# A change to a kernel

A Trainium2 kernel in raw Bass. Each change is traced through the code before it is run; then its result is given, and at the end why.

## The inputs

From the reference program:

~~~python
D_MODEL = 1024
BATCH = 1
SEQ = 1024
DEPTH = 1
CHUNK = 64
D_MLSTM = D_MODEL // 2
D_POOL = D_MODEL - D_MLSTM
N_HEADS = 4
HEAD_DIM = D_MLSTM // N_HEADS
CONV_WIDTH = 4
POOL_WINDOWS = (2, 4, 8, 16)
N_POOL_GROUPS = len(POOL_WINDOWS)
POOL_GROUP_DIM = D_POOL // N_POOL_GROUPS
N_EXPERT_GROUPS = 4
EXPERTS_PER_GROUP = 8
N_EXPERTS = N_EXPERT_GROUPS * EXPERTS_PER_GROUP
TOP_K = 2
D_EXPERT = D_MODEL // 2
MOE_BLOCK = 128
EPS = 1e-6
COL_U = 0
COL_V = COL_U + D_MLSTM
COL_O = COL_V + D_MLSTM
COL_I = COL_O + D_MLSTM
COL_F = COL_I + N_HEADS
COL_P = COL_F + N_HEADS
IN_COLS = COL_P + D_POOL
N_MIXERS = 3
N_HEADS_2 = 16
HEAD_DIM_2 = D_MODEL // N_HEADS_2
Q_BLOCK = 128
SG_CHUNK = 128
SG_WIDTH = D_MODEL
SG_GROUPS = 8
SG_GROUP_DIM = SG_WIDTH // SG_GROUPS
CONV_WIDTH_2 = 31
D_FF = 4 * D_MODEL
N_A = (DEPTH + 2) // N_MIXERS
N_B = (DEPTH + 1) // N_MIXERS
N_C = DEPTH // N_MIXERS
_drawn_inputs = setup_inputs
def setup_inputs(seed=0):
    out = dict(first_inputs(seed))
    for name, value in second_inputs(seed + 1).items():
        if name != "x":
            out[name + "_2"] = value
    return out
def setup_inputs(seed=0):
    import zlib
    import numpy as np
    out = dict(_drawn_inputs(seed))
    spreads = {}
    factors = {'b_igate': 200.0,
     'mlstm_norm_g': 3.845,
     'b_pool': 3.77,
     'b_router_group': 4.393,
     'b_router_expert': 4.141,
     'final_g': 2.733,
     'norm_mix_2': 7.982,
     'fox_q_norm_2': 8.0,
     'fox_k_norm_2': 8.0,
     'norm_mlp_2': 8.0}
    for name, (base, spread) in spreads.items():
        noise = np.random.default_rng([zlib.crc32(name.encode()), seed]).standard_normal(out[name].shape)
        drawn = base * np.exp(spread * noise) if base else spread * noise
        out[name] = jnp.asarray(drawn.astype(out[name].dtype))
    for name, factor in factors.items():
        out[name] = (out[name] * factor).astype(out[name].dtype)
    return out
~~~

## The kernel

This version passes the check below. Parts that the changes do not touch are left out, as marked.

~~~python
from contextlib import ExitStack
import concourse.bass as bass
from concourse import mybir
F32 = mybir.dt.float32
F32R = mybir.dt.float32r
I32 = mybir.dt.int32
U32 = mybir.dt.uint32
BF16 = mybir.dt.bfloat16
ALU = mybir.AluOpType
ACT = mybir.ActivationFunctionType
X = mybir.AxisListType.X
P = 128
S = 1024
D = 1024
TT = S // P
KT = D // P
# ... lines 17 to 24 left out
NE = 32
EG = 4
EPG = NE // EG
NG = EG + NE
# ... lines 29 to 31 left out
MAXB = S * 2 // P + NE
HF = 16
DH = 64
PAIRS = HF // 2
FF = 4096
FB = FF // HALF
def build(nc, a, out):
    top = ExitStack()
    with top:
        def sbuf(ctx, name, shape, dt=F32):
            return ctx.enter_context(nc.sbuf_tensor(name, shape, dt))
# ... lines 43 to 52 left out
        psum = top.enter_context(nc.psum_tensor("psum", [P, 8, HALF], F32))
        bank = [psum[:, i, :] for i in range(8)]
# ... lines 55 to 79 left out
def mixer(nc, a, sbuf, sem, psum, bank, ident, ones, mhalf, mods, x1_dram, normed_dram, moe_dram, rows_dram, chosen):
# ... lines 81 to 85 left out
    with ExitStack() as ctx:
# ... lines 87 to 113 left out
        wr = sbuf(ctx, "w_router", [P, KT, NG])
        br = sbuf(ctx, "b_router", [1, NG])
# ... lines 116 to 138 left out
        s_ma, s_ms, s_me, s_mw = [sem("m_" + n) for n in ("acc", "sums", "row", "stored")]
        s_x = [sem(f"y_x{n}") for n in range(4)]
        s_sq, s_e, s_rs, s_sc, s_h, s_tr, s_hh, s_hl = [sem("y_" + n) for n in
            ("square", "eps", "rstd", "scaled", "h", "turned", "h_high", "h_low")]
# ... lines 143 to 148 left out
        r_z, r_abs, r_ln, r_ch, r_exp, r_st, r_tr, r_pk = [sem("g_" + n) for n in
            ("mask", "abs", "log", "chain", "exp", "stored", "turned", "columns")]
# ... lines 151 to 172 left out
        d_x, d_x1, d_xn = [[sem(f"d_{n}{u}") for u in range(2)] for n in ("x", "x1", "normed")]
# ... lines 174 to 177 left out
        c_den, c_rc, c_sq, c_se, c_rs, c_cf, c_hn, c_h, c_t1, c_y, c_bp = [sem("r_" + n) for n in
            ("den", "recip", "square", "eps", "rstd", "factor", "hn", "turned", "gated", "y", "skip")]
        n_x1, n_sq, n_e, n_rs, n_sc, n_xn, n_tr, n_ht, n_lg, n_lc, n_gain, n_ch = [sem("norm_" + n) for n in
            ("x1", "square", "eps", "rstd", "scaled", "normed", "turned", "hT", "logits", "copied", "gain", "choice")]
        tiles = ([("u", m, m * P) for m in range(HM)] + [("g", 0, 3 * DM)] + [("o", m, 2 * DM + m * P) for m in range(HM)] +
                 [("p", m, 3 * DM + 2 * HM + m * P) for m in range(HM)] + [("v", m, DM + m * P) for m in range(HM)])
        NT = len(tiles)
        first = {kind: [t[0] for t in tiles].index(kind) for kind in "ugpvo"}
        groups = [(0, 0), (1, 0), (0, 1), (1, 1)] + [(n, hf) for n in range(2, NT) for hf in range(2)]
# ... lines 187 to 189 left out
        quota = [8, 4, 4, 4, 4] + [7] * (NT - 5)
        until = [min(NP, sum(quota[:n + 1])) for n in range(NT)]
        summed_in = [max(2, next(n for n in range(NT) if until[n] >= KT * (b + 1)) + 1) for b in range(len(later))]
# ... lines 193 to 202 left out
        with nc.Block() as block:
            @block.sync
            def _(sp):
# ... lines 206 to 223 left out
                def piece(j):
                    b, k = divmod(j, KT)
# ... lines 226 to 260 left out
                for n in range(NT):
                    if n + 2 < NT:
                        weights(n + 2)
                    if n == 0:
# ... lines 265 to 270 left out
                        sp.dma_start(wr[:, :, EG:NG], a["w_router_expert"][0].rearrange("(p k) n -> p k n", k=KT)).then_inc(d_router, 16)
                        sp.dma_start(br[:, 0:EG], a["b_router_group"]).then_inc(d_router, 16)
                        sp.dma_start(br[:, EG:NG], a["b_router_expert"]).then_inc(d_router, 16)
# ... lines 274 to 293 left out
                sp.wait_ge(s_lo, NT - 1)
# ... lines 295 to 301 left out
                sp.wait_ge(s_lo, NT)
# ... lines 303 to 329 left out
            def _(pool):
# ... lines 331 to 342 left out
                for t in range(TT):
# ... lines 344 to 346 left out
                    pool.tensor_tensor(stat[:, t, 1:2], stat[:, t, 0:1], mhalf[:], ALU.pow).then_inc(s_rs, 1)
# ... lines 348 to 405 left out
                pool.wait_ge(ev, 2 * NT)
                for i in range(TT + 2):
# ... lines 408 to 410 left out
                    if n >= 0:
# ... lines 412 to 414 left out
                        pool.tensor_tensor(stat[:, n, 1:2], stat[:, n, 0:1], mhalf[:], ALU.pow).then_inc(n_rs, 1)
                    if i < TT:
# ... lines 417 to 423 left out
                        pool.tensor_tensor(cst[:, 4, :], cst[:, 3, :], mhalf[:].to_broadcast([P, HM]), ALU.pow).then_inc(c_rs, 1)
# ... lines 425 to 429 left out
            def _(act):
# ... lines 431 to 436 left out
                def square(t):
                    act.wait_ge(s_x[t % 4], 16 * (t // 4 + 1))
                    if t >= 1:
                        act.wait_ge(s_sq, t)
                    act.activation(sq[:], xr[:, t % 4, :], ACT.Square, accum_out=stat[:, t, 0:1]).then_inc(s_sq, 1)
# ... lines 442 to 451 left out
                def evac(n, hf):
# ... lines 453 to 463 left out
                    elif kind == "p":
                        ins = act.activation(pp[:, m, at], src, ACT.Copy)
                    elif kind == "o":
# ... lines 467 to 485 left out
                for t in range(4):
                    square(t)
# ... lines 488 to 491 left out
                for t in range(TT):
                    h_high(t)
                    if t + 4 < TT:
                        square(t + 4)
# ... lines 496 to 503 left out
                for n in range(2, NT):
# ... lines 505 to 507 left out
                    if n >= NT - 2:
                        for hf in range(2):
                            pool_out(2 * (n - NT + 2), hf)
                    evac(n, 0)
                    if n >= NT - 2:
                        for hf in range(2):
                            pool_out(2 * (n - NT + 2) + 1, hf)
                    evac(n, 1)
                    if n + 2 < NT:
# ... lines 517 to 551 left out
                act.wait_ge(mm, 2 * NT)
# ... lines 553 to 613 left out
            def _(dve):
# ... lines 615 to 624 left out
                def piece(j):
                    b, k = divmod(j, KT)
# ... lines 627 to 709 left out
                for n in range(NT):
# ... lines 711 to 718 left out
                    if n + 2 < NT:
# ... lines 720 to 753 left out
                dve.wait_ge(mm, 2 * NT)
                out_low(0)
                for i in range(TT + 3):
# ... lines 757 to 802 left out
                    if 0 <= lg < TT:
                        dve.wait_ge(n_lg, lg + 1)
                        dve.tensor_copy(gl8[:, lg, 0:EG], bank[7][:, 0:EG]).then_inc(n_lc, 1)
                        dve.tensor_copy(lg_row[:], bank[7][:, EG:NG]).then_inc(n_lc, 1)
# ... lines 807 to 851 left out
            def _(pe):
# ... lines 853 to 909 left out
                for n in range(2, NT):
                    pe.wait_ge(s_lo, n + 1)
                    for hf in range(2):
                        pe.wait_ge(ev, place[n - 2, hf])
                        product(n, hf)
                        if n >= NT - 3 and 0 <= 2 * (n - NT + 3) + hf - 1 < HM:
                            pool_product(2 * (n - NT + 3) + hf - 1)
# ... lines 917 to 947 left out
                def out_product(ks, mark):
                    for k in ks:
# ... lines 950 to 953 left out
                    if mark is not None:
# ... lines 955 to 959 left out
                pe.wait_ge(ev, 2 * NT)
                pe.wait_ge(s_sl, HM)
                for i in range(TT + 3):
# ... lines 963 to 989 left out
                    if 0 <= lg < TT:
# ... lines 991 to 993 left out
                        for k in range(KT):
                            pe.matmul(bank[7][:, 0:NG], hTt[:, k, :], wr[:, k, :], start=(k == 0), stop=False)
                        pe.matmul(bank[7][:, 0:NG], ones[0:1, :], br[:], start=False, stop=True).then_inc(n_lg, 1)
# ... lines 997 to 1036 left out
def moe(nc, a, sbuf, sem, psum, bank, ident, ones, mhalf, mods, x1_dram, normed_dram, moe_dram, x2_out, chosen):
    gl8, gm8, em8, oh, mem, io = chosen
    with ExitStack() as ctx:
# ... lines 1040 to 1042 left out
        slots = sbuf(ctx, "slots", [P, MAXB + 1], I32)
# ... lines 1044 to 1054 left out
        with ExitStack() as c2:
# ... lines 1056 to 1102 left out
            t_c, t_cm, t_rk, t_ch, t_bt, t_be, t_np, t_row, t_oh, t_sl, t_st, t_go, t_ex, t_x1, t_tob = [sem("t_" + n) for n in
                ("consts", "before_mask", "ranks", "chain", "experts_turned", "block_experts", "pairs", "rows", "onehots", "slots", "slots_ready", "gate_in", "exps", "residual", "block_tokens")]
# ... lines 1105 to 1133 left out
            with nc.Block() as block:
# ... lines 1135 to 1170 left out
                def _(pool):
# ... lines 1172 to 1182 left out
                    pool.memset(slots[:, MAXB:MAXB + 1], 0).then_inc(t_c, 1)
# ... lines 1184 to 1186 left out
                    for m in range(3):
# ... lines 1188 to 1190 left out
                        pool.tensor_copy(idx[:, m % 2:m % 2 + 1], slots[:, m:m + 1]).then_inc(s_ix, 1)
# ... lines 1192 to 1194 left out
                    def gather(n, u, left):
                        if left >= 2:
                            v = 1 - u
                            pool.wait_ge(s_tr, n + 2)
                            pool.tensor_copy(idx[:, v:v + 1], slots[:, bass.ds(n + 3, 1)]).then_inc(s_ix, 1)
# ... lines 1200 to 1207 left out
                def _(pe):
# ... lines 1209 to 1213 left out
                    def project(b, s, par):
                        w = (wh[:, par].rearrange("p (k n) -> p k n", k=KT), wl[:, par].rearrange("p (k n) -> p k n", k=KT))
                        for k in range(KT):
                            if k % 4 == 0:
                                pe.wait_ge(s_wl, s * 2 + (k // 4 + 1))
                            ins = split_mm(pe, b, (hTh[:, k, :], hTl[:, k, :]), (w[0][:, k, :], w[1][:, k, :]), k == 0, k == KT - 1)
                            if k % 4 == 3:
                                ins.then_inc(s_us, 1)
# ... lines 1222 to 1247 left out
                    project(bank[2], 0, 0)
                    project(bank[3], 1, 1)
# ... lines 1250 to 1254 left out
                    def products(n, u, left):
                        if left >= 1:
                            pe.wait_ge(s_hl, n + 2)
                            pe.wait_ge(s_gg, n + 1)
                            project(bank[2], gate_at(n + 1), u)
                            project(bank[3], up_at(n + 1), 1 - u)
# ... lines 1261 to 1323 left out
                def _(dve):
# ... lines 1325 to 1372 left out
                    dve.tensor_copy(slots[:, 0:MAXB], bank[3][:, 0:MAXB]).then_inc(t_sl, 1)
# ... lines 1374 to 1399 left out
        with ExitStack() as c2:
# ... lines 1401 to 1407 left out
            s_fg, s_a, s_b, s_m, s_y, s_sq, s_e, s_rs, s_o = [sem("e_" + n) for n in ("gain", "first", "second", "gated", "residual", "square", "eps", "rstd", "out")]
            s_g = [[sem(f"e_gather{k}{u}") for u in range(4)] for k in range(2)]
            s_st = [sem("e_store0"), sem("e_store1")]
            with nc.Block() as block:
                @block.sync
                def _(sp):
                    sp.dma_start(fg[:], a["final_g"].rearrange("(o n) -> o n", o=1).to_broadcast([P, D])).then_inc(s_fg, 16)
                    sp.dma_start(grow[:], mods[GATE_F:GATE_F + 1, :].to_broadcast([P, D])).then_inc(s_fg, 16)
                    for t in range(TT):
                        sp.wait_ge(s_o, t + 1)
# ... lines 1418 to 1421 left out
                def _(pool):
                    def root(t):
                        pool.wait_ge(s_sq, t + 1)
                        pool.tensor_scalar(stat[:, t, 0:1], stat[:, t, 0:1], 1.0 / D, EPS, ALU.mult, ALU.add).then_inc(s_e, 1)
                        pool.wait_ge(s_e, t + 1)
                        pool.tensor_tensor(stat[:, t, 1:2], stat[:, t, 0:1], mhalf[:], ALU.pow).then_inc(s_rs, 1)
                    for t in range(TT):
# ... lines 1429 to 1434 left out
                        if t >= 3:
                            root(t - 3)
                    for t in range(TT - 3, TT):
                        root(t)
                @block.scalar
                def _(act):
                    def square(t):
                        act.wait_ge(s_y, t + 1)
                        if t >= 1:
                            act.wait_ge(s_sq, t)
                        act.activation(sq[:], x1[:, t, :], ACT.Square, accum_out=stat[:, t, 0:1]).then_inc(s_sq, 1)
                    for t in range(TT):
# ... lines 1447 to 1450 left out
                        if t >= 1:
                            square(t - 1)
                    square(TT - 1)
                @block.vector
                def _(dve):
                    def close(t):
# ... lines 1457 to 1459 left out
                        dve.scalar_tensor_tensor(xo[:, t % 2, :], x1[:, t, :], stat[:, t, 1:2], fg[:], ALU.mult, ALU.mult).then_inc(s_o, 1)
# ... lines 1461 to 1479 left out
def norm_turn(nc, ctx, tag, sbuf, sem, psum, ident, mhalf, gain_row, mods, scale_at, shift_at, hTh, hTl, src, src_dram, ahead=None):
# ... lines 1481 to 1487 left out
    s_sq, s_e, s_rs, s_sc, s_xn, s_tr, s_hi, s_lo, s_rows, s_gain = [sem(tag + "_" + n) for n in
        ("square", "eps", "rstd", "scaled", "normed", "turned", "high", "low", "mod_rows", "gain")]
# ... lines 1490 to 1492 left out
    with nc.Block() as block:
        @block.sync
        def _(sp):
# ... lines 1496 to 1500 left out
            if src_dram is not None:
# ... lines 1502 to 1507 left out
        def _(act):
# ... lines 1509 to 1511 left out
            for t in range(TT):
                if src_dram is not None:
# ... lines 1514 to 1522 left out
        def _(pool):
            for t in range(TT):
# ... lines 1525 to 1527 left out
                pool.tensor_tensor(stat[:, t, 1:2], stat[:, t, 0:1], mhalf[:], ALU.pow).then_inc(s_rs, 1)
        @block.vector
        def _(dve):
            def normed(t):
                dve.wait_ge(s_rs, t + 1)
                if t >= 2:
                    dve.wait_ge(s_tr, t - 1)
                dve.scalar_tensor_tensor(xn[:, t % 2, :], src[:, t % ring, :], stat[:, t, 1:2], gain[:], ALU.mult, ALU.mult).then_inc(s_sc, 1)
                dve.wait_ge(s_sc, t + 1)
                dve.tensor_tensor(xn[:, t % 2, :], xn[:, t % 2, :], shift[:], ALU.add).then_inc(s_xn, 1)
# ... lines 1538 to 1543 left out
            normed(0)
            for t in range(TT):
                if t + 1 < TT:
                    normed(t + 1)
# ... lines 1548 to 1557 left out
def attention(nc, a, sbuf, sem, psum, bank, ident, ones, mhalf, mods, x2_dram, f_dram, o_dram):
    w_pk = a["fox_w_in_2"][0].rearrange("(p k) n -> p k n", k=KT)
    with ExitStack() as outer:
# ... lines 1561 to 1613 left out
        with ExitStack() as c2:
            W3 = 3 * P
            QUADS = TT // 2
            NG = PAIRS * 2 * QUADS
            NT = PAIRS * TT
            NB = NT // 2
# ... lines 1620 to 1639 left out
            mone = sbuf(c2, "minus_one", [P, 1])
            mn = sbuf(c2, "row_min", [P, 4])
            rs = sbuf(c2, "row_sum", [P, 4])
            rows = (slice(0, DH), slice(DH, P))
            s_gain, s_gn, s_c = sem("a_gain"), sem("a_gain_scaled"), sem("a_consts")
            s_w, s_wh, s_wl = sem("a_w_loaded"), sem("a_w_high"), sem("a_w_low")
            s_pj, s_raw, s_vh, s_vl = sem("a_projected"), sem("a_qk_rows"), sem("a_v_high"), sem("a_v_low")
            s_sq, s_ss, s_e, s_rq, s_qn = sem("a_square"), sem("a_sums"), sem("a_eps"), sem("a_rstd"), sem("a_qk_normed")
            s_lg, s_add, s_ex, s_rc, s_p = sem("a_logits"), sem("a_forgotten"), sem("a_exp"), sem("a_recip"), sem("a_probs")
# ... lines 1649 to 1662 stand in the diff
            def probs(n, u):
                g = n % QUADS
                buf = po_ if g % 2 else pe_
# ... lines 1666 to 1673 stand in the diff
                    def weights(m):
                        i, c = divmod(m, 2)
                        if m >= 1:
                            sp.wait_ge(s_wl, m)
                        for g in range(3):
                            sp.dma_start(w[:, :, g * P:(g + 1) * P], w_pk[:, 4 * c:4 * c + 4, g * D + i * P:g * D + (i + 1) * P]).then_inc(s_w, 16)
# ... lines 1680 to 1692 left out
                    for i in range(PAIRS):
                        if i + 1 < PAIRS:
                            forget(i + 1, 0)
                            forget(i + 1, 1)
                        for m in (2 * i + 5, 2 * i + 6):
                            if m < 2 * PAIRS:
                                weights(m)
                        sp.wait_ge(s_o, 8 * i + 8)
                        sp.dma_start(o_dram[i * P:(i + 1) * P, :], o[:]).then_inc(s_st, 16)
                    sp.wait_ge(s_st, 16 * PAIRS)
                @block.gpsimd
                def _(pool):
                    pool.memset(cf[:], 0.0).then_inc(s_c, 1)
                    pool.memset(mone[:], -1.0).then_inc(s_c, 1)
                    pool.memset(kl[:].bitcast(F32), 0.0).then_inc(s_c, 1)
                    pool.tensor_copy(idb[:], ident[:]).then_inc(s_c, 1)
                    pool.wait_ge(s_c, 4)
                    pool.affine_select(out=cf[:], in_=cf[:], compare_op=ALU.is_ge, fill=-NEG, base=0,
                                       pattern=[[-1, P]], channel_multiplier=1).then_inc(s_c, 1)
# ... lines 1712 to 1739 stand in the diff
                        for k in ks:
                            if k == 0 and q >= 1:
                                pe.wait_ge(s_raw, q)
                                pe.wait_ge(s_vl, q)
                            if k % 4 == 0:
                                pe.wait_ge(s_wl, 2 * i + k // 4 + 1)
                            ins = split_mm(pe, bank[4][:, 0:W3], (hTh[:, k, at], hTl[:, k, at]), (wh[:, k, :], wl[:, k, :]), k == 0, k == KT - 1)
                            if k % 4 == 3:
                                ins.then_inc(s_pj, 1)
                    def logits(n, u):
                        if not 0 <= n < NG:
                            return
                        i, h, g = where(n)
                        t, j = 2 * g + u, 2 * n + u
                        b = 2 * (j % 2)
                        if u == 0:
                            pe.wait_ge(s_hi, z_batch[4 * i + g] + 1)
                            pe.wait_ge(s_lo, z_batch[4 * i + g] + 1)
                        if j >= 2:
                            pe.wait_ge(s_add, j - 1)
                        width = (t + 1) * P
                        at = slice(t * P, width)
                        for c in range(0, width, HALF):
                            m = min(HALF, width - c)
                            pe.matmul(bank[b + c // HALF][:, 0:m], qs[:, i % 2, h, at], kh[:, i % 2, h, c:c + m], start=True, stop=False)
# ... lines 1765 to 1770 stand in the diff
                            pe.wait_ge(s_hi, z - 1)
                            pe.wait_ge(s_lo, z - 1)
                        if b == 0:
                            pe.wait_ge(s_p, 2 * n + 2)
                        for s in (2 * b, 2 * b + 1):
                            for u in range(2):
                                if s > 2 * g + u:
                                    continue
                                at = (s % 2) * 2 * P + (u * P if s <= 2 * g else 0)
# ... lines 1780 to 1785 stand in the diff
                        if b == 0 and n >= 2:
                            pe.wait_ge(s_o, n - 1)
                        pe.wait_ge(s_lo, z_block[n, b] + 1)
                        for s in (2 * b, 2 * b + 1):
                            v = va[:, i % 2, s, 2 * DH * h:2 * DH * (h + 1)]
                            if s <= 2 * g:
                                out_, at = bank[7][:, half:half + 2 * P], slice((s % 2) * 2 * P, (s % 2 + 1) * 2 * P)
                            else:
                                out_, at = bank[7][:, half + P:half + 2 * P], slice(2 * P, 3 * P)
                            pe.matmul(out_, v, pTh[:, y % 2, at], start=s == 0, stop=False)
# ... lines 1796 to 1801 stand in the diff
                            pe.wait_ge(s_lo, z - 1)
                        pe.wait_ge(s_qn, m + 1)
                        for x in range(2):
# ... lines 1805 to 1830 stand in the diff
                        i, c = divmod(m, 2)
                        act.wait_ge(s_w, 48 * (m + 1))
# ... lines 1833 to 1844 stand in the diff
                        if y >= 2:
# ... lines 1846 to 1859 stand in the diff
                            act.wait_ge(s_t, z_batch[q // 2 - 2] + 1)
                        act.activation(qk[:, q % 4, :], bank[4][:, 0:2 * P], ACT.Copy).then_inc(s_raw, 1)
# ... lines 1862 to 1872 stand in the diff
                        src = bank[5 + z % 2]
                        act.wait_ge(s_t, z + 1)
                        for h in range(2):
                            act.activation(qs[rows[h], i % 2, h, at], src[rows[h], 0:2 * P], ACT.Copy, scale=gq[rows[h], 2:3])
                            act.activation(kh[rows[h], i % 2, h, at], src[rows[h], 2 * P:HALF], ACT.Copy, scale=gq[rows[h], 1:2])
                            ins = act.activation(kh[rows[1 - h], i % 2, h, at], src[rows[h], 2 * P:HALF], ACT.Copy, scale=gq[rows[h], 1:2])
                        ins.then_inc(s_hi, 1)
# ... lines 1880 to 1916 stand in the diff
                            dve.wait_ge(s_f[h], 16 * (i + 1))
                        if n >= 2 and u == 0:
                            dve.wait_ge(s_t, z_block[n - 2, (n - 2) % QUADS] + 1)
                        dve.wait_ge(s_lg, j + 1)
                        b = 2 * (j % 2)
# ... lines 1922 to 1953 stand in the diff
                        src = bank[5 + z % 2]
                        dve.wait_ge(s_hi, z + 1)
                        for h in range(2):
                            dve.scalar_tensor_tensor(qs[rows[1 - h], i % 2, h, at], src[rows[h], 0:2 * P], gq[rows[h], 2:3],
                                                     qs[rows[h], i % 2, h, at].bitcast(F32), ALU.mult, ALU.subtract)
                            ins = dve.scalar_tensor_tensor(kl[rows[h], i % 2, h, at], src[rows[h], 2 * P:HALF], gq[rows[h], 1:2],
                                                           kh[rows[h], i % 2, h, at].bitcast(F32), ALU.mult, ALU.subtract)
                        ins.then_inc(s_lo, 1)
                    dve.wait_ge(s_gain, 64)
                    dve.tensor_scalar(gq[:, 2:3], gq[:, 0:1], -DH ** -0.5, None, ALU.mult).then_inc(s_gn, 1)
# ... lines 1964 to 1994 stand in the diff
        hi = {m: sbuf(c2, "fox_out_" + m + "_high", [P, KT, S], F32R) for m in ("o", "w")}
        lo = {m: sbuf(c2, "fox_out_" + m + "_low", [P, KT, S], F32R) for m in ("o", "w")}
        mix = sbuf(c2, "fox_mix", [P, 2, HALF])
        grow = sbuf(c2, "fox_gate_row", [P, D])
        src = {"o": o_dram.rearrange("(k p) n -> p k n", p=P), "w": a["fox_w_out_2"][0].rearrange("(k p) n -> p k n", p=P)}
        s_ld = {m: [sem("p_load_" + m + "0"), sem("p_load_" + m + "1")] for m in ld}
        s_x, s_hi, s_lo, s_m, s_g, s_r = [sem("p_" + n) for n in ("x2", "high", "low", "mm", "gated", "residual")]
        with nc.Block() as block:
# ... lines 2003 to 2018 left out
            def _(pe):
                def product(j, b, k):
                    t, hf = divmod(j, 2)
# ... lines 2022 to 2035 left out
            def _(dve):
# ... lines 2037 to 2041 left out
                for j in range(2 * TT):
                    t, hf = divmod(j, 2)
# ... lines 2044 to 2050 left out
def mlp(nc, a, sbuf, sem, psum, bank, ident, ones, mhalf, mods, x3, hTh, hTl, out):
    W = 2 * P
    NB = FF // W
    NO = 2 * TT
    with ExitStack() as c2:
# ... lines 2056 to 2077 left out
        s_h, s_rl, s_sq, s_gh, s_gl, s_o, s_r = [sem("h_" + n) for n in ("hidden", "relu", "squared", "g_high", "g_low", "out", "residual")]
        groups = [(0, 0), (1, 0), (0, 1), (1, 1)]
        def over_blocks(eng, body):
            with eng.Fori(0, NB // 2 - 1) as i:
                for u in range(2):
                    body(i * 2 + u, u, False)
            for u in range(2):
                body(NB - 2 + u, u, u == 1)
        with nc.Block() as block:
            @block.sync
            def _(sp):
# ... lines 2089 to 2098 left out
                for t in range(TT):
                    sp.wait_ge(s_r, (NB - 1) * NO + 2 * t + 2 + 4)
# ... lines 2101 to 2103 left out
            def _(pe):
                pe.sem_inc(s_h, 1)
                pe.sem_inc(s_o, 1)
                def products(n, u, last):
# ... lines 2108 to 2116 left out
                    for j in range(NO):
                        t, hf = divmod(j, 2)
# ... lines 2119 to 2126 left out
                        ins.then_inc(s_o, 1)
                over_blocks(pe, products)
            @block.scalar
            def _(act):
# ... lines 2131 to 2134 left out
                def step(n, u, last):
                    act.wait_ge(s_w2s, n + 1)
                    act.wait_ge(s_o, n * NO + 1)
# ... lines 2138 to 2152 left out
            def _(dve):
# ... lines 2154 to 2161 left out
                def step(n, u, last):
# ... lines 2163 to 2176 left out
                    for j in range(NO):
                        t, hf = divmod(j, 2)
# ... lines 2179 to 2181 left out
                        dve.wait_ge(s_o, n * NO + j + 2)
# ... lines 2183 to 2201 left out
~~~

## The check

Each version is built for the chip and then run in the instruction-level simulator with its race detector on. The run must end, and the outputs must be finite and agree with the reference within bounds. A version can fail by a data race, a semaphore race, a deadlock, NaN or inf, wrong values, a read of memory that it has not written, or a refusal by the build. The simulator fills memory that was never written with NaN and refuses most reads of bytes that still belong to an earlier tile. The race detector takes semaphore waits and drains, with what follows from them, as order. Queue order serves between TensorE's matmuls and transposes, except in the row-tile case below; on another engine it does not order a compute instruction's write after an earlier compute instruction's read, whatever the distance. It also counts as data races, when nothing orders them, two engines on one PSUM bank and 32-partition quadrant, reads included; two matmuls from different row tiles of one tiling mode into one bank and quadrant; and two Pool instructions in which different Q7 cores both read or both write the same 16 partitions, the cores being counted from each operand's start partition. A wait on an engine's compute instruction covers its earlier compute instructions. Most reads of SBUF or PSUM bytes last written under another tensor's name are refused, padding included.

## Change 1, to the kernel above

~~~diff
--- before.py
+++ after.py
@@ -1649,14 +1649,22 @@
             s_t, s_hi, s_lo, s_pv = sem("a_turned"), sem("a_turned_high"), sem("a_turned_low"), sem("a_pv")
             s_oc, s_o, s_st = sem("a_out_copied"), sem("a_out_added"), sem("a_out_stored")
             s_f = [sem("a_F0"), sem("a_F1")]
-            slots = range(-TT, NG)
+            heads = range(-TT, NG + QUADS, QUADS)
             z_block, z_batch, y_block = {}, {}, {}
-            for n in slots:
-                for b in range(n % QUADS + 1 if n >= 0 else 0):
+            def number(n, blocks):
+                for b in range(blocks if 0 <= n < NG else 0):
                     y_block[n, b] = len(y_block)
                     z_block[n, b] = len(z_block) + len(z_batch)
-                if n % 2 == 0 and 0 <= (n + 6) // 2 < NB:
-                    z_batch[(n + 6) // 2] = len(z_block) + len(z_batch)
+            def number_batch(m):
+                if 0 <= m < NB:
+                    z_batch[m] = len(z_block) + len(z_batch)
+            for n in heads:
+                number(n - 1, 4)
+                number(n, 1)
+                number_batch(n // 2 + 3)
+                number(n + 1, 2)
+                number(n + 2, 3)
+                number_batch(n // 2 + 4)
             def where(n):
                 i, r = divmod(n, 2 * QUADS)
                 return i, r // QUADS, r % QUADS
@@ -1666,8 +1674,6 @@
                 width = (2 * g + 1 + u) * P
                 start = 0 if u == 0 else (7 * P if g % 2 else 5 * P)
                 return buf[:, start:start + width]
-            def batch_in(n):
-                return (n + 6) // 2 if n % 2 == 0 and 0 <= (n + 6) // 2 < NB else None
             with nc.Block() as block:
                 @block.sync
                 def _(sp):
@@ -1712,28 +1718,33 @@
                     pool.wait_ge(s_c, 5)
                     pool.tensor_copy(cm[:], cf[:]).then_inc(s_c, 1)
                     def root(m):
+                        if not 0 <= m < NB:
+                            return
                         pool.wait_ge(s_ss, m + 1)
                         pool.tensor_scalar(ss[:, m % 2, :], ss[:, m % 2, :], 1.0 / DH, EPS, ALU.mult, ALU.add).then_inc(s_e, 1)
                         pool.wait_ge(s_e, m + 1)
                         pool.tensor_tensor(ss[:, m % 2, :], ss[:, m % 2, :], mhalf[:].to_broadcast([P, 8]), ALU.pow).then_inc(s_rq, 1)
-                    def share(j):
-                        n, u = divmod(j, 2)
-                        pool.wait_ge(s_ex, j + 1)
-                        pool.tensor_tensor(rs[:, j % 4:j % 4 + 1], rs[:, j % 4:j % 4 + 1], mone[:], ALU.pow).then_inc(s_rc, 1)
-                        pool.wait_ge(s_rc, j + 1)
-                        pool.tensor_scalar(probs(n, u), probs(n, u), rs[:, j % 4:j % 4 + 1], None, ALU.mult).then_inc(s_p, 1)
-                    for n in slots:
-                        if batch_in(n) is not None:
-                            root(batch_in(n))
-                        if 0 <= n + 1 < NG:
-                            for u in range(2):
-                                share(2 * (n + 1) + u)
+                    def share(n):
+                        if not 0 <= n < NG:
+                            return
+                        for u in range(2):
+                            j = 2 * n + u
+                            pool.wait_ge(s_ex, j + 1)
+                            pool.tensor_tensor(rs[:, j % 4:j % 4 + 1], rs[:, j % 4:j % 4 + 1], mone[:], ALU.pow).then_inc(s_rc, 1)
+                            pool.wait_ge(s_rc, j + 1)
+                            pool.tensor_scalar(probs(n, u), probs(n, u), rs[:, j % 4:j % 4 + 1], None, ALU.mult).then_inc(s_p, 1)
+                    for n in heads:
+                        share(n)
+                        root(n // 2 + 3)
+                        share(n + 1)
+                        share(n + 2)
+                        root(n // 2 + 4)
+                        share(n + 3)
                 @block.tensor
                 def _(pe):
                     pe.wait_ge(s_c, 6)
-                    def project(n, ks):
-                        q = n + TT
-                        if q >= NT:
+                    def project(q, ks):
+                        if not 0 <= q < NT:
                             return
                         i, t = divmod(q, TT)
                         at = slice(t * P, (t + 1) * P)
@@ -1765,6 +1776,8 @@
                             pe.matmul(bank[b + c // HALF][:, 0:m], qs[:, i % 2, h, at], kl[:, i % 2, h, c:c + m], start=False, stop=c + m < width)
                         pe.matmul(bank[b + c // HALF][:, m - P:m], idb[:], cm[:], start=False, stop=True).then_inc(s_lg, 1)
                     def turn_probs(n, b):
+                        if not 0 <= n < NG:
+                            return
                         i, h, g = where(n)
                         z = z_block[n, b]
                         if z >= 2:
@@ -1780,6 +1793,8 @@
                                 ins = pe.transpose(bank[5 + z % 2][:, at:at + P], probs(n, u)[:, s * P:(s + 1) * P], ident[:])
                         ins.then_inc(s_t, 1)
                     def weigh(n, b):
+                        if not 0 <= n < NG:
+                            return
                         i, h, g = where(n)
                         y = y_block[n, b]
                         half = (n % 2) * 2 * P
@@ -1796,6 +1811,8 @@
                             ins = pe.matmul(out_, v, pTl[:, y % 2, at], start=False, stop=s == 2 * g + 1)
                         ins.then_inc(s_pv, 1)
                     def turn_batch(m):
+                        if not 0 <= m < NB:
+                            return
                         z = z_batch[m]
                         if z >= 2:
                             pe.wait_ge(s_hi, z - 1)
@@ -1805,26 +1822,44 @@
                             for u in range(2):
                                 ins = pe.transpose(bank[5 + z % 2][:, (2 * x + u) * P:(2 * x + u + 1) * P], qk[:, 2 * (m % 2) + u, x * P:(x + 1) * P], ident[:])
                         ins.then_inc(s_t, 1)
-                    for n in slots:
+                    for n in heads:
+                        logits(n, 0)
+                        logits(n, 1)
+                        project(n + 7, range(0, 6))
+                        turn_probs(n - 1, 0)
+                        weigh(n - 2, 2)
+                        turn_probs(n - 1, 1)
+                        project(n + 7, range(6, KT))
+                        turn_probs(n - 1, 2)
+                        weigh(n - 1, 0)
+                        weigh(n - 1, 1)
+                        turn_probs(n - 1, 3)
                         logits(n + 1, 0)
-                        project(n, (0, 1))
                         logits(n + 1, 1)
-                        project(n, (2, 3))
-                        if n >= 0:
-                            g = n % QUADS
-                            turn_probs(n, 0)
-                            project(n, (4,))
-                            for b in range(g + 1):
-                                if b < g:
-                                    turn_probs(n, b + 1)
-                                    project(n, (5 + b,))
-                                elif g < 3:
-                                    project(n, range(5 + g, KT))
-                                weigh(n, b)
-                        else:
-                            project(n, range(4, KT))
-                        if batch_in(n) is not None:
-                            turn_batch(batch_in(n))
+                        project(n + 8, range(0, 3))
+                        weigh(n - 1, 2)
+                        weigh(n - 1, 3)
+                        turn_probs(n, 0)
+                        logits(n + 2, 0)
+                        project(n + 8, range(3, KT))
+                        turn_batch(n // 2 + 3)
+                        logits(n + 2, 1)
+                        weigh(n, 0)
+                        project(n + 9, range(KT))
+                        turn_probs(n + 1, 0)
+                        turn_probs(n + 1, 1)
+                        logits(n + 3, 0)
+                        logits(n + 3, 1)
+                        weigh(n + 1, 0)
+                        weigh(n + 1, 1)
+                        project(n + 10, range(0, 4))
+                        turn_probs(n + 2, 0)
+                        turn_probs(n + 2, 1)
+                        project(n + 10, range(4, KT))
+                        turn_probs(n + 2, 2)
+                        weigh(n + 2, 0)
+                        turn_batch(n // 2 + 4)
+                        weigh(n + 2, 1)
                 @block.scalar
                 def _(act):
                     def high_weights(m):
@@ -1833,12 +1868,16 @@
                         if i >= 1:
                             act.wait_ge(s_pj, 2 * (TT * i - 1) + c + 1)
                         act.activation(wh[:, 4 * c:4 * c + 4, :], w[:], ACT.Copy).then_inc(s_wh, 1)
-                    def exp(j):
-                        n, u = divmod(j, 2)
+                    def exp(n, u):
+                        if not 0 <= n < NG:
+                            return
+                        j = 2 * n + u
                         act.wait_ge(s_add, j + 1)
                         act.activation(probs(n, u), probs(n, u), ACT.Exp, scale=-1.0, bias=mn[:, j % 4:j % 4 + 1],
                                        accum_out=rs[:, j % 4:j % 4 + 1]).then_inc(s_ex, 1)
                     def high_probs(n, b):
+                        if not 0 <= n < NG:
+                            return
                         z, y = z_block[n, b], y_block[n, b]
                         width = HALF if b < n % QUADS else 3 * P
                         act.wait_ge(s_t, z + 1)
@@ -1846,14 +1885,17 @@
                             act.wait_ge(s_pv, y - 1)
                         act.activation(pTh[:, y % 2, 0:width], bank[5 + z % 2][:, 0:width], ACT.Copy).then_inc(s_hi, 1)
                     def copy_out(n):
+                        if not 0 <= n < NG:
+                            return
                         i, h, g = where(n)
                         act.wait_ge(s_pv, y_block[n, g] + 1)
                         if g == 0 and h == 0 and i >= 1:
                             act.wait_ge(s_st, 16 * i)
                         half = (n % 2) * 2 * P
                         act.activation(o[rows[h], 2 * g * P:2 * (g + 1) * P], bank[7][rows[1 - h], half:half + 2 * P], ACT.Copy).then_inc(s_oc, 1)
-                    def rows_out(n):
-                        q = n + TT
+                    def rows_out(q):
+                        if not 0 <= q < NT:
+                            return
                         i, t = divmod(q, TT)
                         act.wait_ge(s_pj, 2 * q + 2)
                         if q >= 4:
@@ -1862,11 +1904,15 @@
                         act.activation(va[:, i % 2, t, :].rearrange("p (a d) -> p a d", d=DH)[:, 0:4:3, :],
                                        bank[4][:, 2 * P:W3].rearrange("p (h d) -> p h d", d=DH), ACT.Copy).then_inc(s_vh, 1)
                     def square(m):
+                        if not 0 <= m < NB:
+                            return
                         act.wait_ge(s_raw, 2 * m + 2)
                         if m >= 1:
                             act.wait_ge(s_ss, m)
                         act.activation(sq[:], qk[:, 2 * (m % 2):2 * (m % 2) + 2, :], ACT.Square).then_inc(s_sq, 1)
                     def high_batch(m):
+                        if not 0 <= m < NB:
+                            return
                         i, c = divmod(m, 4)
                         z = z_batch[m]
                         at = slice(2 * c * P, 2 * (c + 1) * P)
@@ -1880,37 +1926,52 @@
                     high_weights(0)
                     high_weights(1)
                     act.wait_ge(s_gn, 1)
-                    for n in slots:
-                        if batch_in(n - 1) is not None:
-                            high_batch(batch_in(n - 1))
-                        if n >= 1:
-                            copy_out(n - 1)
-                        if 0 <= n + 1 < NG:
-                            exp(2 * n + 2)
-                        if n >= 0:
-                            high_probs(n, 0)
-                        if n % TT == TT - 1 and n // TT + 2 < PAIRS:
-                            high_weights(2 * (n // TT + 2))
-                        if 0 <= n + 1 < NG:
-                            exp(2 * n + 3)
-                        if n >= 0:
-                            for b in range(1, n % QUADS + 1):
-                                high_probs(n, b)
-                        if n + TT < NT:
-                            rows_out(n)
-                            if n % 2 == 1:
-                                square((n + 7) // 2)
-                        if n % TT == TT - 1 and n // TT + 2 < PAIRS:
-                            high_weights(2 * (n // TT + 2) + 1)
-                    copy_out(NG - 1)
+                    for n in heads:
+                        fresh = n % TT == 0 and 0 <= n and n // TT + 1 < PAIRS
+                        if fresh:
+                            high_weights(2 * (n // TT + 1))
+                        exp(n, 0)
+                        exp(n, 1)
+                        high_probs(n - 1, 0)
+                        high_probs(n - 1, 1)
+                        rows_out(n + 7)
+                        square(n // 2 + 3)
+                        high_probs(n - 1, 2)
+                        high_probs(n - 1, 3)
+                        if fresh:
+                            high_weights(2 * (n // TT + 1) + 1)
+                        copy_out(n - 2)
+                        exp(n + 1, 0)
+                        exp(n + 1, 1)
+                        high_probs(n, 0)
+                        rows_out(n + 8)
+                        copy_out(n - 1)
+                        high_batch(n // 2 + 3)
+                        exp(n + 2, 0)
+                        exp(n + 2, 1)
+                        high_probs(n + 1, 0)
+                        high_probs(n + 1, 1)
+                        rows_out(n + 9)
+                        square(n // 2 + 4)
+                        exp(n + 3, 0)
+                        copy_out(n)
+                        copy_out(n + 1)
+                        high_probs(n + 2, 0)
+                        high_probs(n + 2, 1)
+                        exp(n + 3, 1)
+                        rows_out(n + 10)
+                        high_probs(n + 2, 2)
+                        high_batch(n // 2 + 4)
                 @block.vector
                 def _(dve):
                     def low_weights(m):
                         c = m % 2
                         dve.wait_ge(s_wh, m + 1)
                         dve.tensor_tensor(wl[:, 4 * c:4 * c + 4, :], w[:], wh[:, 4 * c:4 * c + 4, :].bitcast(F32), ALU.subtract).then_inc(s_wl, 1)
-                    def forgotten(j):
-                        n, u = divmod(j, 2)
+                    def forgotten(n, u):
+                        if not 0 <= n < NG:
+                            return
+                        j = 2 * n + u
                         i, h, g = where(n)
                         width = (2 * g + u + 1) * P
                         if u == 0 and g == 0:
@@ -1922,32 +1983,43 @@
                         dve.tensor_tensor_reduce(probs(n, u), psum[:, b:b + 2, :].rearrange("p b n -> p (b n)")[:, 0:width], F[:, h, 0:width],
                                                  1.0, -NEG, ALU.add, ALU.min, mn[:, j % 4:j % 4 + 1]).then_inc(s_add, 1)
                     def low_probs(n, b):
+                        if not 0 <= n < NG:
+                            return
                         z, y = z_block[n, b], y_block[n, b]
                         width = HALF if b < n % QUADS else 3 * P
                         dve.wait_ge(s_hi, z + 1)
                         dve.tensor_tensor(pTl[:, y % 2, 0:width], bank[5 + z % 2][:, 0:width], pTh[:, y % 2, 0:width].bitcast(F32), ALU.subtract).then_inc(s_lo, 1)
                     def add_out(n):
+                        if not 0 <= n < NG:
+                            return
                         i, h, g = where(n)
                         at = slice(2 * g * P, 2 * (g + 1) * P)
                         half = (n % 2) * 2 * P
                         dve.wait_ge(s_oc, n + 1)
                         dve.tensor_tensor(o[rows[h], at], o[rows[h], at], bank[7][rows[h], half:half + 2 * P], ALU.add).then_inc(s_o, 1)
-                    def v_low(n):
-                        q = n + TT
+                    def v_low(q):
+                        if not 0 <= q < NT:
+                            return
                         i, t = divmod(q, TT)
                         dve.wait_ge(s_vh, q + 1)
                         v = va[:, i % 2, t, :].rearrange("p (a d) -> p a d", d=DH)
                         dve.tensor_tensor(v[:, 1:3, :], bank[4][:, 2 * P:W3].rearrange("p (h d) -> p h d", d=DH), v[:, 0:4:3, :].bitcast(F32), ALU.subtract).then_inc(s_vl, 1)
                     def sums(m):
+                        if not 0 <= m < NB:
+                            return
                         dve.wait_ge(s_sq, m + 1)
                         if m >= 2:
                             dve.wait_ge(s_qn, m - 1)
                         dve.tensor_reduce(ss[:, m % 2, :], sq[:].rearrange("p t (x d) -> p (t x) d", d=DH), X, ALU.add).then_inc(s_ss, 1)
                     def normed(m):
+                        if not 0 <= m < NB:
+                            return
                         dve.wait_ge(s_rq, m + 1)
                         at = qk[:, 2 * (m % 2):2 * (m % 2) + 2, :].rearrange("p t (x d) -> p (t x) d", d=DH)
                         dve.tensor_tensor(at, at, ss[:, m % 2, :].unsqueeze(2).to_broadcast([P, 8, DH]), ALU.mult).then_inc(s_qn, 1)
                     def low_batch(m):
+                        if not 0 <= m < NB:
+                            return
                         i, c = divmod(m, 4)
                         z = z_batch[m]
                         at = slice(2 * c * P, 2 * (c + 1) * P)
@@ -1964,31 +2036,44 @@
                     dve.wait_ge(s_gn, 1)
                     low_weights(0)
                     low_weights(1)
-                    for n in slots:
-                        if 0 <= n + 1 < NG:
-                            forgotten(2 * n + 2)
-                        if batch_in(n - 1) is not None:
-                            low_batch(batch_in(n - 1))
-                        if n >= 1:
-                            add_out(n - 1)
-                        if batch_in(n) is not None:
-                            sums(batch_in(n))
-                        if n >= 0:
-                            low_probs(n, 0)
-                        if n % TT == TT - 1 and n // TT + 2 < PAIRS:
-                            low_weights(2 * (n // TT + 2))
-                        if 0 <= n + 1 < NG:
-                            forgotten(2 * n + 3)
-                        if batch_in(n) is not None:
-                            normed(batch_in(n))
-                        if n >= 0:
-                            for b in range(1, n % QUADS + 1):
-                                low_probs(n, b)
-                        if n + TT < NT:
-                            v_low(n)
-                        if n % TT == TT - 1 and n // TT + 2 < PAIRS:
-                            low_weights(2 * (n // TT + 2) + 1)
-                    add_out(NG - 1)
+                    for n in heads:
+                        fresh = n % TT == 0 and 0 <= n and n // TT + 1 < PAIRS
+                        forgotten(n, 0)
+                        forgotten(n, 1)
+                        low_probs(n - 2, 2)
+                        low_batch(n // 2 + 2)
+                        if fresh:
+                            low_weights(2 * (n // TT + 1))
+                        low_probs(n - 1, 0)
+                        low_probs(n - 1, 1)
+                        v_low(n + 7)
+                        sums(n // 2 + 3)
+                        low_probs(n - 1, 2)
+                        low_probs(n - 1, 3)
+                        forgotten(n + 1, 0)
+                        forgotten(n + 1, 1)
+                        normed(n // 2 + 3)
+                        if fresh:
+                            low_weights(2 * (n // TT + 1) + 1)
+                        low_probs(n, 0)
+                        add_out(n - 2)
+                        v_low(n + 8)
+                        forgotten(n + 2, 0)
+                        add_out(n - 1)
+                        forgotten(n + 2, 1)
+                        low_batch(n // 2 + 3)
+                        low_probs(n + 1, 0)
+                        low_probs(n + 1, 1)
+                        v_low(n + 9)
+                        forgotten(n + 3, 0)
+                        sums(n // 2 + 4)
+                        forgotten(n + 3, 1)
+                        add_out(n)
+                        low_probs(n + 2, 0)
+                        normed(n // 2 + 4)
+                        low_probs(n + 2, 1)
+                        v_low(n + 10)
+                        add_out(n + 1)
 def fox_out(nc, a, sbuf, sem, psum, bank, ident, ones, mhalf, mods, x2_dram, o_dram, x3):
     with ExitStack() as c2:
         ld = {m: sbuf(c2, "fox_out_" + m, [P, 2, S]) for m in ("o", "w")}
~~~

### Trace

1. The diff, hunk by hunk.
- Numbering: `slots` and `batch_in` go; `heads = range(-TT, NG + QUADS, QUADS)` gives -8, -4, ..., 64. `z_block`, `z_batch` and `y_block` are refilled by `number` and `number_batch`.
- Pool: `root` gets a guard; `share` takes a whole n (`rs`, probs, `s_rc`, `s_p`).
- PE: `project` takes q; the turn and weigh functions get guards; a fixed order per head (banks 0-3 logits, 4 projection, 5/6 turns, 7 weigh).
- ACT: guards and a new order of `exp`, `high_probs`, `copy_out`, `rows_out`, `square`, `high_batch`, `high_weights`.
- DVE: guards and a new order of `forgotten`, `low_probs`, `add_out`, `v_low`, `sums`, `normed`, `low_batch`, `low_weights`.

2. Constants: QUADS = 4, TT = 8, NG = 64, NT = 64, NB = 32. Does the numbering match issue order? Numbered per head: (n-1,0..3), (n,0), batch n/2+3, (n+1,0..1), (n+2,0..2), batch n/2+4. PE turns run in just this order. ACT high copies do too. DVE runs `low_probs(n - 2, 2)`, `low_batch(n // 2 + 2)` first, the previous head's tail, then the same list up to (n+2,1). The y order of `weigh` likewise carries (n-2,2) into the next head. Head 64 finishes with (62,2) and (63,0..3). Batches: head -8 gives 0, head -4 gives 1 and 2, head 0 gives 3 and 4, head 56 gives 31. All counts agree.

3. Other counters. `logits`, `forgotten`, `exp` and `share` all go n, n+1, n+2, n+3. Projection q goes n+7..n+10: head -8 gives 0,1,2, head 56 gives 63. `square(n // 2 + 3)` needs `s_raw >= n+8`, met by `rows_out(n + 7)`. `copy_out` and `add_out` go n-2, n-1, n, n+1, ending with 63 in head 64. Consistent.

4. Weights. At head 8(i-1), `high_weights(2i)` waits for `s_pj >= 2*(8i-1)+1`, met by `project(n + 7, range(0, 6))`; the second waits for one more, met by `range(6, KT)`. `project(n + 8, ...)` waits on `s_wl` 2i+1 and, at k = 4, 2i+2. SP's `weights(5)` waits `s_wl >= 5` and `weights(6)` waits `s_wl >= 6`, reached in head 8; the o store then waits on `s_o >= 8`, and `copy_out(8)` comes later in head 8. No cycle. The initial SP loads are in lines left out; `forgotten(0, 0)` precedes `low_weights(2)` in both versions, so their order matters no more than before.

5. Is there a deadlock inside a head? PE `turn_probs(n-1,0)` needs low of (n-2,2), which DVE does after `forgotten(n,·)`, whose logits were issued first. `turn_probs(n-1,3)` needs low of (n-1,1). `high_probs(n-1,2)` needs `weigh(n-1,0)`, issued earlier. `project(n + 8)` needs `v_low(n + 7)`, which follows `low_probs(n-1,1)`. `turn_batch(n // 2 + 3)` needs `normed`, whose root follows `share(n)`. `weigh(n,0)` needs `s_o >= n-1`, `add_out(n-2)`, standing right after `low_probs(n,0)`. `turn_probs(n+2,2)` needs low of (n+2,0), after `add_out(n)`, which needs `copy_out(n)`, whose weigh is done. Every wait points backward, so the order runs through.

6. Buffer reuse. `rows_out(n + 8)` at head 8 writes `va[:, 0, 0]`, last read by `weigh(7,·)`; ACT first passes `high_probs(8,0)`, waiting on turn (8,0), issued on PE after `weigh(7,3)`. Matmuls complete in order, so that is closed. `qk` slot q%4 is guarded by `s_t` of batch q//2-2. `forgotten(n,0)` waits for the last turn of n-2, which itself waited on `s_p`, so `probs`, `rs` and `mn` are safe.

7. Bank 7. `half = (n % 2) * 2 * P` puts consecutive n in two halves of one 2 KiB bank. `weigh` writes all 128 partitions (v has 2*DH = 128 columns). `copy_out` reads `bank[7][rows[1 - h], ...]` on ACT and `add_out` reads `bank[7][rows[h], ...]` on DVE. Disjoint columns do not help: the Trainium skill's PSUM page says two engines on one bank and quadrant collide, even at different addresses. What kept `weigh(n,0)` off the reads of n-1? Before the change, DVE issued `add_out(n - 1)` before `low_probs(n, 0)`. Thus `pe.wait_ge(s_lo, z_block[n, b] + 1)` covered `add_out(n-1)`, and through `s_oc` also `copy_out(n-1)`. The explicit wait `s_o >= n-1` covers only `add_out(n-2)`.

8. The same question for the new order, head 0. After `weigh(0,0)` (y = 0) sets `s_pv` to 1, ACT may do `copy_out(0)` once it gets there: after `high_probs(1,1)`, `rows_out(9)`, `square(4)`, `exp(3,0)`. PE goes on with `project(9)`, turns (1,0) and (1,1), `logits(3,·)`, then `weigh(1,0)` and `weigh(1,1)` into bank 7. `weigh(1,0)` has n = 1, so no `s_o` wait; its `s_lo` wait covers DVE up to `low_probs(1,0)`. DVE reaches `add_out(0)` only after `forgotten(3,1)`, later. Hence no wait on PE covers `copy_out(0)`.

9. Is it ordered the other way, `copy_out(0)` after `weigh(1,1)`? ACT's waits before it: `s_pj` of `project(9)`, `s_t` of turn (1,1), and `s_add` of `forgotten(3,0)`, which waits for `logits(3,0)`. All these PE instructions are issued before `weigh(1,0)`. `high_probs(1,1)` with y = 2 waits for `s_pv >= 1`, only `weigh(0,0)`. So neither side is ordered: ACT reads partitions 64-127 of bank 7 while PE may write them. The same holds for `add_out(0)` on DVE against `weigh(1,1)`.

10. A middle head, n = 4. `copy_out(2)` stands after `high_probs(3,3)`, so it follows `weigh(3,1)`. PE's `weigh(3,2)` and `weigh(3,3)` wait only for the low copies of (3,2) and (3,3); `add_out(2)` comes after `low_probs(4,0)`. Unordered too. Later `weigh(4,0)` waits for `s_o >= 3`, `add_out(2)`, while `copy_out(3)` and `add_out(3)` are still open. The hazard repeats through every pair.

11. Weighing up. Numbering, counts, weights and buffer reuse hold, and no deadlock is found. The values would be right if timing were kind, since the halves differ. The lost order between the reads of bank 7 and the next quad's weigh matmuls is first met in head 0 and holds by structure, so a data race on the PSUM bank is the forecast.

Verdict before the run: it fails with a data race (chance of passing: 5 in 100).

### Result

The version failed with a data race.

~~~text
PsumBankConflict: PSUM bank conflict (core 0): Activation READ(psum) and the earlier PE WRITE(psum) both use PSUM bank 7, partitions 64-95, and nothing orders them: the earlier instruction is PE instruction #5208 and engine Activation is only synchronized with PE instructions through #5195.
Prior Instruction I-7708 :  PE Matmult out=[dt.float32@psum_set+3968:[[4096, 128], [1, 128]]] in=[dt.float32r@probsT_low_set+256:[[1024, 128], [1, 128]], dt.float32r@v_high_low_set+768:[[4096, 128], [1, 128]]] start_tensor_calc=False stop_tensor_calc=True tile_size=(128, 128) tile_position=(0, 0)  update:S[a_pv]++1
Current Instruction I-12039 : ACT Activation wait:S[a_pv]>=1 out=[dt.float32@outT_set:[[1024, 64], [1, 256]]] in=[dt.float32@psum_set+265728:[[4096, 64], [1, 256]], 0, 1, 0] func=ActivationFunctionType.Copy  update:S[a_out_copied]++1
~~~

## Trying a fix

Steps 8 and 9 found this fault: PE #5208 (`psum_set+3968`) is the last matmul of `weigh(1, 1)`, and I-12039 (`a_pv` >= 1) is `copy_out(0)`, synchronized only through #5195. Each quad needs `s_o >= n`, and `copy_out(n - 2)` and `add_out(n - 2)` must move forward to avoid deadlock.

~~~diff
--- before.py
+++ after.py
@@ -1799,6 +1799,6 @@
                         y = y_block[n, b]
                         half = (n % 2) * 2 * P
-                        if b == 0 and n >= 2:
-                            pe.wait_ge(s_o, n - 1)
+                        if b == 0 and n >= 1:
+                            pe.wait_ge(s_o, n)
                         pe.wait_ge(s_lo, z_block[n, b] + 1)
                         for s in (2 * b, 2 * b + 1):
@@ -1935,4 +1935,5 @@
                         high_probs(n - 1, 0)
                         high_probs(n - 1, 1)
+                        copy_out(n - 2)
                         rows_out(n + 7)
                         square(n // 2 + 3)
@@ -1941,5 +1942,4 @@
                         if fresh:
                             high_weights(2 * (n // TT + 1) + 1)
-                        copy_out(n - 2)
                         exp(n + 1, 0)
                         exp(n + 1, 1)
@@ -2047,4 +2047,5 @@
                         low_probs(n - 1, 0)
                         low_probs(n - 1, 1)
+                        add_out(n - 2)
                         v_low(n + 7)
                         sums(n // 2 + 3)
@@ -2057,5 +2058,4 @@
                             low_weights(2 * (n // TT + 1) + 1)
                         low_probs(n, 0)
-                        add_out(n - 2)
                         v_low(n + 8)
                         forgotten(n + 2, 0)
~~~

`s_o >= n` puts both reads of quad n-1 before `weigh(n, 0)`, and `s_pv` puts them after quad n-1's matmuls, so bank 7 is ordered both ways. The new risk is deadlock. The moved pair needs only `weigh(n - 2, 2)` and the turns (n-1,0) and (n-1,1), all issued before `weigh(n - 1, 0)`; the other three quads' additions also depend on earlier PE work only. The output store at a new pair needs nothing later. Counts keep their order; a hidden second fault remains possible. Chance of passing: 88 in 100.

The patched version passed the check.

The run confirms the two-sided order on bank 7 and no deadlock; no chip ran it. The patch cures the fault, giving up the overlap of `weigh(n, 0)` with quad n-1's reads. "Needs only" is wrong: `exp(n, 1)` and, when `fresh`, `high_weights` precede `copy_out(n - 2)`. "Earlier PE work only" is wrong: `copy_out` can wait for `s_st`. Neither move was run alone.

## Why change 1 failed

The check's rule decides: two engines on one PSUM bank and quadrant need an order, whatever the columns. Before the change, `add_out(n - 1)` stood ahead of `low_probs(n, 0)`, so the `s_lo` wait of `weigh(n, 0)` carried both reads. The Trainium skill's PSUM page says that such an overlap raises `PSUM_COLLISION` and mostly corrupts reads, so a chip is exposed whenever the accesses coincide.

The trace in hindsight. The forecast was right, and by the real cause. Steps 7 to 9 decided it, and they hold: the lost order, the missing wait on PE, and the open other direction with `weigh(1,1)`.

Step 4 rested in part on initial SP loads in lines left out. The first run stopped at the conflict, so it did not test step 5's finding of no deadlock. The patched version ran to the end, but with a tighter wait and two calls moved, so it does not prove that step for the order as first written. The open reads in step 10 are the same hazard, which the tighter `s_o` wait also closes.

To carry over. When queues are reordered around a PSUM bank used in halves, look for the wait that a neighbouring instruction's position used to carry, and test each matmul into the bank against every other engine's access to either half in the same 32-partition quadrants, in both directions.
